# A change to a kernel

A Trainium2 kernel in raw Bass. Each change is traced through the code before it is run; then its result is given, and at the end why.

## The inputs

From the reference program:

~~~python
D_MODEL = 2048
BATCH = 1
SEQ = 512
DEPTH = 1
CTX_LEN = 256
GRID_W = 64
N_DIR = 2
D_MIX = D_MODEL
SSD_WIDTH = D_MIX // 2
GDN_WIDTH = D_MIX - SSD_WIDTH
SSD_HEAD_DIM = 64
SSD_HEADS = SSD_WIDTH // SSD_HEAD_DIM
SSD_GROUPS = 2
SSD_HEADS_PER_GROUP = SSD_HEADS // SSD_GROUPS
SSD_STATE = 128
SSD_CONV_DIM = SSD_WIDTH + 2 * SSD_GROUPS * SSD_STATE
GDN_HEAD_DIM = 128
GDN_HEADS = GDN_WIDTH // GDN_HEAD_DIM
GDN_CONV_DIM = 3 * GDN_WIDTH
CONV_K = 5
CHUNK = 128
EPS = 1e-6
OFF_XBC = D_MIX
OFF_DT = OFF_XBC + SSD_CONV_DIM
OFF_QKV = OFF_DT + N_DIR * SSD_HEADS
OFF_BETA = OFF_QKV + GDN_CONV_DIM
OFF_ALPHA = OFF_BETA + N_DIR * GDN_HEADS
IN_DIM = OFF_ALPHA + N_DIR * GDN_HEADS
DEPTH_2 = 2
N_MEM = 256
W_MEM = D_MODEL // 4
W_CONV = (D_MODEL - W_MEM) // 2
W_DIFF = D_MODEL - W_MEM - W_CONV
W_MIX = W_CONV + W_DIFF + W_MEM
CONV_GROUP_DIM = 128
CONV_GROUPS = W_CONV // CONV_GROUP_DIM
CONV_WIDTH = 3
DIFF_V_DIM = 128
DIFF_HALF_DIM = 64
MEM_HEAD_DIM = 128
def setup_inputs(seed=0):
    out = dict(first_inputs(seed))
    for name, value in second_inputs(seed + 1).items():
        if name != "x":
            out[name + "_2"] = value
    return out
def setup_inputs(seed=0):
    import zlib
    import numpy as np
    out = dict(_drawn_inputs(seed))
    spreads = {}
    factors = {'c_ctx': 3.634,
     'b_ada': 3.205,
     'conv_ssd_b': 5.177,
     'ssd_d': 3.224,
     'ssd_norm_w': 2.763,
     'gdn_norm_w': 4.775,
     'conv_b_2': 6.095,
     'diff_q_norm_g_2': 7.679,
     'diff_k_norm_g_2': 8.0,
     'lambda_k2_2': 5.373,
     'diff_head_norm_g_2': 7.5,
     'mem_norm_g_2': 8.0,
     'mem_q_norm_g_2': 8.0,
     'mem_k_norm_g_2': 8.0}
    for name, (base, spread) in spreads.items():
        noise = np.random.default_rng([zlib.crc32(name.encode()), seed]).standard_normal(out[name].shape)
        drawn = base * np.exp(spread * noise) if base else spread * noise
        out[name] = jnp.asarray(drawn.astype(out[name].dtype))
    for name, factor in factors.items():
        out[name] = (out[name] * factor).astype(out[name].dtype)
    return out
~~~

## The kernel

This version passes the check below. Parts that the changes do not touch are left out, as marked.

~~~python
import numpy as np
import concourse.bass as bass
from concourse import mybir
from contextlib import ExitStack
F32 = mybir.dt.float32
F32R = mybir.dt.float32r
BF16 = mybir.dt.bfloat16
ACT = mybir.ActivationFunctionType
ALU = mybir.AluOpType
AX = mybir.AxisListType
P = 128
D = 2048
KT = D // P
LAT, CTX = 512, 256
# ... lines 15 to 18 left out
SSD_W, SSD_H, SSD_P, SSD_N, SSD_G = 1024, 16, 64, 128, 2
# ... lines 20 to 31 left out
LAYERS = 2
W_CONV, W_DIFF, W_MEM = 768, 768, 512
IN2 = 4 * W_CONV + 4 * W_DIFF + 2 * W_MEM
MEMTOK = 256
DH, MH = W_DIFF // P, W_MEM // P
# ... lines 37 to 97 left out
    def sb(self, name, shape, dt=F32, side=None):
        return self.ctx.enter_context(self.nc.sbuf_tensor(f"{self.name}_{name}", shape, dt, side=side))
    def pb(self, name, n=512):
        return self.ctx.enter_context(self.nc.psum_tensor(f"{self.name}_{name}", [P, n], F32))
    def sem(self, name):
        self.sems.append(self.nc.alloc_semaphore(f"{self.name}_{name}"))
        return self.sems[-1]
# ... lines 105 to 136 left out
def front(nc, dr, cols, c_lat, ident, x_sb, rs, unit_stage, unit_loaded, obuf, kv_stored, sc):
# ... lines 138 to 143 left out
    NU = len(seq)
    assert NU == (NB + NK) * UN
    pe_order, held = [], []
    for i, (kind, b, u) in enumerate(seq):
# ... lines 148 to 169 left out
    with Phase(nc, "front") as ph:
# ... lines 171 to 178 left out
        mrs, ones = ph.sb("mrs", [P, MEMTOK]), ph.sb("ones", [P, P])
# ... lines 180 to 183 left out
        c_loaded, ones_loaded, cols_loaded, mem_loaded = *(ph.sem(n) for n in ("c_loaded", "ones_loaded", "cols_loaded")), [ph.sem(f"mem_loaded{q}") for q in range(4)]
# ... lines 185 to 196 left out
        with nc.Block() as block:
            @block.sync
            def _(sp):
# ... lines 200 to 205 left out
                sp.dma_start(cact[:], dr.cT).then_inc(c_loaded, 16)
                for q in range(4):
                    sp.dma_start(memT[:, 4 * q:4 * q + 4, :], dr.memT.rearrange("(k p) t -> p k t", p=P)[:, 4 * q:4 * q + 4, :]).then_inc(mem_loaded[q], 16)
                for i, (kind, b, u) in enumerate(seq):
# ... lines 210 to 214 left out
                    src = dr.w_ada[b, u] if kind == "a" else dr.w_kv[b, u]
                    sp.dma_start(stage[:, i % DEEP, :, :].rearrange("p k n -> p (k n)"), src).then_inc(w_loaded[i % DEEP], 16)
                    if i == 0:
                        sp.dma_start(ident[:], dr.consts[:, C_ID:C_ID + P]).then_inc(ones_loaded, 16)
                        sp.dma_start(ones[:], dr.consts[:, C_ONES:C_ONES + P]).then_inc(ones_loaded, 16)
# ... lines 220 to 231 left out
            def _(pe):
# ... lines 233 to 240 left out
                for i in pe_order:
# ... lines 242 to 274 left out
                    if i == XSUM_AT:
                        pe.wait_ge(x_added, KT)
                        pe.matmul(pst[0][:], ones[:], xsq[:, (KT - 1) % XBUF, 0:LAT], start=True, stop=True)
                        pe.matmul(pst[1][:, 0:CTX], ones[:], xsq[:, (KT - 1) % XBUF, LAT:TOK], start=True, stop=True).then_inc(x_summed, 1)
            @block.scalar
            def _(act):
                act.wait_ge(c_loaded, 16)
# ... lines 282 to 290 left out
                for i, (kind, b, u) in enumerate(seq):
# ... lines 292 to 299 left out
                    if i in square_at:
# ... lines 301 to 303 left out
                        act.activation(msq[:, q % 2, :, :], memT[:, 4 * q:4 * q + 4, :], ACT.Square).then_inc(m_squared, 1)
# ... lines 305 to 307 left out
                    if i in xsq_at:
# ... lines 309 to 312 left out
                        act.activation(xsq[:, k % XBUF, :], x_sb[:, k, :], ACT.Square).then_inc(x_squared, 1)
# ... lines 314 to 320 left out
            def _(dve):
# ... lines 322 to 335 left out
                for q in range(4):
                    dve.wait_ge(m_hi, q + 1)
                    at = slice(4 * q, 4 * q + 4)
                    dve.tensor_tensor(u_lo[:, at, :], memT[:, at, :], u_hi[:, at, :].bitcast(F32), ALU.subtract).then_inc(m_lo, 1)
# ... lines 340 to 400 left out
W_TILES = [("s", 0), ("B", 0), ("C", 0)] + [("x", n) for n in range(4)] + [("k", n) for n in range(8)] + [("B", 1), ("C", 1)] \
# ... lines 402 to 408 left out
    for t, (kind, n) in enumerate(W_TILES):
# ... lines 410 to 424 left out
class Handover:
    def __init__(self, ph, room):
        self.ph = ph
# ... lines 428 to 430 left out
        self.c_loaded, self.eps_ready = ph.sem("c_loaded"), ph.sem("eps_ready")
# ... lines 432 to 437 left out
        self.neg, self.strict, self.ones = (self.ph.sb(n, [P, w], side="right") for n, w in (("neg", 2 * P), ("strict", 2 * P), ("ones", P)))
# ... lines 439 to 449 left out
def project_and_scan(nc, dr, cols, c_lat, x, stage, w_loaded, wg, kv_stored, tq, ident, sc, early):
# ... lines 451 to 456 left out
    NU = len(seq)
# ... lines 458 to 462 left out
        return LAT if W_TILES[t][0] in ("q", "z") else TOK
# ... lines 464 to 471 left out
    evac_at = {last[t] + 4: t for t in range(len(W_TILES))}
# ... lines 473 to 488 left out
    norm_at = {max(i for i in sum_at if sum_at[i] // 4 == g) + 4: g for g in range(SSD_G)}
# ... lines 490 to 515 left out
    with Phase(nc, "proj") as ph:
# ... lines 517 to 520 left out
        cb, ones = ph.sb("cb", [P, LCH, P]), ph.sb("ones", [P, P])
# ... lines 522 to 542 left out
        tb, s1, s2, nb = (ph.pb(n) for n in ("tb", "s1", "s2", "nb"))
# ... lines 544 to 553 left out
        evacuated, taps_done, silu_done = ph.sem("evacuated"), ph.sem("taps_done"), ph.sem("silu_done")
        stored = [ph.sem(f"stored{j}") for j in range(OB)]
        zeroed, c_loaded, b_loaded, cum_loaded = ph.sem("zeroed"), ph.sem("c_loaded"), ph.sem("b_loaded"), ph.sem("cum_loaded")
# ... lines 557 to 562 left out
        squared, summed, var_ready, root_ready, y_out, y_stored = (
            ph.sem(n) for n in ("squared", "summed", "var_ready", "root_ready", "y_out", "y_stored"))
# ... lines 565 to 608 left out
        with nc.Block() as block:
            @block.sync
            def _(sp):
# ... lines 612 to 622 left out
                def load_gate(j):
                    if j == 0:
                        for n in range(2):
                            sp.wait_ge(kv_stored[n], 16 * LAYERS * 2 * W_MEM // 512)
# ... lines 627 to 630 left out
                def load_early():
                    def const(t, at, n):
                        sp.dma_start(t, dr.consts[:, at:at + n]).then_inc(early.c_loaded, 16)
# ... lines 634 to 648 left out
                for i in range(NU + TAIL):
# ... lines 650 to 653 left out
                    if i == 9:
                        sp.dma_start(ones[:], dr.consts[:, C_ONES:C_ONES + P]).then_inc(c_loaded, 16)
                        sp.dma_start(dsk[:], dr.ssd_d[0, :].partition_broadcast(P)).then_inc(c_loaded, 16)
# ... lines 657 to 660 left out
                    if i == 14:
                        sp.wait_ge(u_left, KT)
                        sp.dma_start(neg, dr.consts[:, C_NEG:C_NEG + 2 * P].rearrange("p (d q) -> p d q", d=2)).then_inc(c_loaded, 16)
# ... lines 664 to 676 left out
                    if i in store_at:
# ... lines 678 to 681 left out
                        else:
                            sp.wait_ge(evacuated, t + 1)
# ... lines 684 to 698 left out
            def _(pool):
                pool.wait_ge(c_loaded, 48)
# ... lines 701 to 740 left out
            def _(pe):
                def start_unit(i):
                    t, hu = seq[i]
                    if hu == 0 and t >= LEAD:
# ... lines 745 to 747 left out
                        else:
                            pe.wait_ge(evacuated, before + 1)
# ... lines 750 to 761 left out
                def turn(e):
# ... lines 763 to 770 left out
                    for c in chunks:
                        src = y[:, c, n % 4 * P:(n % 4 + 1) * P] if kind == "y" else target(t)[:, c * P:(c + 1) * P]
# ... lines 773 to 803 left out
                def sum_squares(n):
                    if n == 0:
                        pe.wait_ge(c_loaded, 48)
                    pe.wait_ge(squared, n + 1)
                    pe.matmul(s1[:], ones[:], tmp[:, n % 2, :], start=(n % 4 == 0), stop=(n % 4 == 3)).then_inc(summed, 1)
# ... lines 809 to 827 left out
                def early_sums():
                    pe.wait_ge(early.c_loaded, 64)
# ... lines 830 to 863 left out
            def _(act):
# ... lines 865 to 875 left out
                def evacuate(t):
# ... lines 877 to 879 left out
                    if kind == "s":
# ... lines 881 to 883 left out
                        act.drain().then_inc(evacuated, 1)
# ... lines 885 to 887 left out
                    if kind == "z":
                        act.activation(dst, lat_t[:], ACT.Silu).then_inc(evacuated, 1)
# ... lines 890 to 897 left out
                    op.then_inc(evacuated, 1)
# ... lines 899 to 924 left out
                def early_parts(i):
                    if i == early_square:
                        act.wait_ge(early.kc_loaded, 16)
                        act.wait_ge(g_summed, D // 512)
                        act.activation(csq, early.kT[:, :, LAT:TOK], ACT.Square).then_inc(early.kc_squared, 1)
# ... lines 930 to 941 left out
                    if i in early_decay_lat:
                        d, half = early_decay_lat[i]
# ... lines 944 to 957 left out
                for i in range(LEAD * W_U, NU + TAIL):
# ... lines 959 to 969 left out
                    if i in sum_at:
# ... lines 971 to 974 left out
                        act.activation(tmp[:, n % 2, :], zt[:, n % 4, :], ACT.Square).then_inc(squared, 1)
                    if i - 1 in norm_at:
                        act.wait_ge(var_ready, norm_at[i - 1] + 1)
# ... lines 978 to 980 left out
            def _(dve):
# ... lines 982 to 985 left out
                def left_u(k):
                    dve.wait_ge(u_rounded, k + 1)
                    dve.tensor_tensor(u_lo[:, k, :], x[:, k, :], u_hi[:, k, :].bitcast(F32), ALU.subtract).then_inc(u_left, 1)
                def taps(t):
                    dve.wait_ge(evacuated, t + 1)
# ... lines 991 to 1003 left out
                def decay(i):
                    if i == 14:
                        dve.wait_ge(evacuated, 1)
# ... lines 1007 to 1056 left out
                def take(e):
                    kind, n, part = e
                    dve.wait_ge(turned, turn_no[e] + 1)
                    if kind == "y":
                        dve.wait_ge(evacuated, tile_no["z", n] + 1)
# ... lines 1062 to 1094 left out
                def add_head(n, i):
# ... lines 1096 to 1100 left out
                    dve.tensor_tensor(at, at, nb[:, 0:LCH * SSD_P].rearrange("p (c e) -> p c e", c=LCH), ALU.add).then_inc(y_ready, 1)
# ... lines 1102 to 1113 left out
                def early_shift(n, chunks, loaded, shifted):
                    d, h = divmod(n, GDN_HG)
                    if n == 0:
                        dve.wait_ge(loaded, 32)
                        dve.wait_ge(early.c_loaded, 64)
# ... lines 1119 to 1144 left out
                for i in range(LEAD * W_U, NU + TAIL):
# ... lines 1146 to 1164 left out
                    if i in norm_at:
                        dve.wait_ge(summed, 4 * norm_at[i] + 4)
# ... lines 1167 to 1177 left out
def gdn(nc, dr, cols, tq, ident, pre):
# ... lines 1179 to 1228 left out
    with Phase(nc, "gdn") as ph:
        qT, kT, vT, E = ph.sb("qT", [P, HG, LAT]), pre.kT, pre.vT, pre.E
        zT = ph.sb("zT", [P, HG, LAT])
        sk, sq = ph.sb("sk", [P, HG, LAT]), ph.sb("sq", [P, HG, LAT])
# ... lines 1233 to 1235 left out
        level, ones, eps = pre.level, pre.ones, pre.eps
# ... lines 1237 to 1241 left out
        r, vn, vp, S, Sd = (ph.sb(n, [P, 2, GW]) for n in ("r", "vn", "vp", "S", "Sd"))
# ... lines 1243 to 1247 left out
        c_loaded, eps_ready, tt_zeroed = pre.c_loaded, pre.eps_ready, ph.sem("tt_zeroed")
# ... lines 1249 to 1290 left out
        with nc.Block() as block:
# ... lines 1292 to 1341 left out
            def _(pool):
                pool.wait_ge(c_loaded, 64)
# ... lines 1344 to 1392 left out
            def _(pe):
# ... lines 1394 to 1504 left out
                pe.wait_ge(c_loaded, 64)
# ... lines 1506 to 1533 left out
            def _(act):
# ... lines 1535 to 1596 left out
                def square_ctx(i):
# ... lines 1598 to 1600 left out
                    act.activation(sk[:, :, 0:CTX], kT[:, :, LAT:TOK], ACT.Square).then_inc(kc_squared, 1)
# ... lines 1602 to 1611 left out
                def square_k(i, half):
                    act.wait_ge(kl_loaded, 16 * (i + 1))
                    act.wait_ge(kc_unit, i + 1)
                    act.activation(sk[:, PAIRS[half], :], kT[:, PAIRS[half], 0:LAT], ACT.Square).then_inc(kl_squared, 1)
                def square_q(i, half):
# ... lines 1617 to 1619 left out
                    act.activation(sq[:, PAIRS[half], :], qT[:, PAIRS[half], :], ACT.Square).then_inc(q_squared, 1)
                def root(t, half, sem):
                    act.drain()
                    act.activation(t[:, PAIRS[half], :], t[:, PAIRS[half], :], ACT.Exp, scale=-0.5).then_inc(sem, 1)
                def square_o(i, n, half):
# ... lines 1625 to 1628 left out
                    for h in range(HG)[PAIRS[half]]:
                        op = act.activation(osq[:], o[:, ENDS[n], h * P:(h + 1) * P], ACT.Square, accum_out=var[:, n * HG + h:n * HG + h + 1])
# ... lines 1631 to 1636 left out
                def at_middle(i, t, v):
# ... lines 1638 to 1650 left out
                    if (t, v) == (1, 2):
                        root(sq, 0, q_root)
# ... lines 1653 to 1658 left out
                def at_end(i, t, v):
# ... lines 1660 to 1667 left out
                    if (t, v) == (1, 2):
                        root(sq, 1, q_root)
# ... lines 1670 to 1702 left out
                for pair in range(2):
                    for n in (2 * pair, 2 * pair + 1):
                        for half in range(2):
                            square_o(NG - 1, n, half)
                    root_o(NG - 1, 2 * pair, 2 * pair + 2)
            @block.vector
            def _(dve):
                dve.wait_ge(c_loaded, 64)
# ... lines 1711 to 1747 left out
                def unit_k(i, half):
                    dve.wait_ge(kl_root, 2 * i + half + 1)
                    part = PAIRS[half]
                    dve.tensor_tensor(kT[:, part, 0:LAT], kT[:, part, 0:LAT], sk[:, part, :], ALU.mult).then_inc(kl_unit, 1)
                def unit_q(i, half):
                    dve.wait_ge(q_root, 2 * i + half + 1)
                    part = PAIRS[half]
                    dve.tensor_tensor(qT[:, part, :], qT[:, part, :], sq[:, part, :], ALU.mult).then_inc(q_unit, 1)
# ... lines 1756 to 1771 left out
                def weighted_at(s, t, v):
# ... lines 1773 to 1775 left out
                    elif v < NS:
                        d, half = divmod(v - 1, 2)
                        weighted(s, d, range(HG)[PAIRS[half]])
# ... lines 1779 to 1839 left out
                for s in range(STEPS):
                    i, t = split_step(s)
                    for v in SLOTS:
                        shifts = SHIFTS[min(i, 1)].get((t, v), ())
# ... lines 1844 to 1861 left out
                        if i + 1 < NG:
                            for n in SHIFTS_NEXT.get((t, v), ()):
# ... lines 1864 to 1876 left out
                        if i + 1 < NG:
                            for n in CTX_SHIFTS.get((t, v), ()):
# ... lines 1879 to 1894 left out
TILES = []
for _h in range(DH):
    TILES += [("v", _h), ("q", _h), ("k", _h), ("g", _h)]
    if _h < MH:
        TILES += [("mq", _h), ("mg", _h)]
for _k in range(CT):
    TILES += [("c", _k), ("x", _k), ("s", _k), ("b", _k)]
N_IN = len(TILES)
TILES += [("o", _n) for _n in range(KT)]
# ... lines 1904 to 1906 left out
for _t in range(LEAD_TILES, len(TILES)):
# ... lines 1908 to 1911 left out
NU = len(UNITS)
# ... lines 1913 to 1916 left out
FIRST_COL |= {"mq": 4 * W_CONV + 4 * W_DIFF, "mg": 4 * W_CONV + 4 * W_DIFF + W_MEM}
# ... lines 1918 to 1920 left out
def weight_units(w_in, w_out):
    out = np.empty((LAYERS, NU, P, UK * P), w_in.dtype)
    for l in range(LAYERS):
        w_y = w_out[l][Y_ROWS]
        for j, (t, half) in enumerate(UNITS):
            kind, n = TILES[t]
            if j < LEAD_UNITS:
                rows = w_in[l][half * LEAD_K * P:(half + 1) * LEAD_K * P]
                two = [rows[:, FIRST_COL[TILES[t + m][0]] + TILES[t + m][1] * P:][:, 0:P].reshape(LEAD_K, P, P) for m in range(2)]
# ... lines 1930 to 1932 left out
            part = w[half * UK * P:(half + 1) * UK * P, c0:c0 + P]
# ... lines 1934 to 1941 left out
def layers(nc, dr, cols, c_lat, ident, rs, x, x_rs):
    NQ_ALL = LAYERS * NU
# ... lines 1944 to 1952 left out
    HEAD_AT = [next(j for j, (t, _) in enumerate(UNITS) if TILES[t] == ("v", h)) for h in range(DH)]
# ... lines 1954 to 1956 left out
    LAST = [LEAD_UNITS - 2 + t // 2 if t < LEAD_TILES else last_unit(t) for t in range(len(TILES))]
    evac_at, evac_a, evac_d = {}, {}, {}
    na = nd = 0
    for l in range(LAYERS):
        for t, (kind, _) in enumerate(TILES):
            beat = NU * l + (LAST[t + 1] if t == N_IN else LAST[t]) + 1 + (t in (0, 1, 2, 3))
            evac_at.setdefault(beat, []).append((l, t))
            na += kind in ("v", "g", "mg", "c", "s")
            nd += kind in ("q", "k", "mq", "x", "b", "o")
            evac_a[l, t], evac_d[l, t] = na, nd
    norms, norm_at = [], {}
    for l in range(LAYERS):
        at = [(7, "mk", 0), (11, "mk", 1)]
        for h in range(DH):
            at += [(HEAD_AT[h] + 4, "q", h), (HEAD_AT[h] + 6, "k", h), (HEAD_AT[h] + 15, "y", h)]
            if h < MH:
                at.append((HEAD_AT[h] + 10, "mq", h))
        if l < LAYERS - 1:
            at += [(max(LAST[N_IN + n], LAST[N_IN + 1]) + 1, "x", n) for n in range(KT)]
        for beat, kind, n in sorted(at):
            norm_at.setdefault(NU * l + beat, []).append(len(norms))
            norms.append((l, kind, n))
    with_log = [kind != "x" or n == KT - 1 for _, kind, n in norms]
    to_inv = [kind != "x" for _, kind, n in norms]
    def logs_before(e):
        return sum(with_log[:e])
    def invs_before(e):
        return sum(to_inv[:e])
    turns, turn_at = [], {}
    for l in range(LAYERS):
        at = [(7, "mv", 0), (8, "mv", 1)]
        for h in range(DH):
# ... lines 1989 to 1991 left out
        for beat, kind, n in sorted(at):
# ... lines 1993 to 1995 left out
    score_at = {NU * l + HEAD_AT[h] + 7 + b: (l, h, b) for l in range(LAYERS) for h in range(DH) for b in range(LCH)}
    mscore_at = {NU * l + HEAD_AT[m] + 12: (l, m) for l in range(LAYERS) for m in range(MH)}
    pv_at = {NU * l + HEAD_AT[h] + 10 + b: (l, h, b) for l in range(LAYERS) for h in range(DH) for b in range(LCH)}
    mpv_at = {NU * l + HEAD_AT[m] + 15 + g: (l, m, g) for l in range(LAYERS) for m in range(MH) for g in range(2)}
    y_at = {NU * l + HEAD_AT[h] + 16: (l, h) for l in range(LAYERS) for h in range(DH)}
    alibi_at = {NU * l + HEAD_AT[h] + 12: l * DH + h + 1 for l in range(LAYERS) for h in range(DH)}
    my_at = {NU * l + HEAD_AT[m] + 17: (l, m) for l in range(LAYERS) for m in range(MH)}
    with Phase(nc, "lay") as ph:
# ... lines 2004 to 2011 left out
        mk = room[:, 0:1024].rearrange("p (h m) -> p h m", h=MH)
# ... lines 2013 to 2017 left out
        sq = room[:, 6144:7168].rearrange("p (j t) -> p j t", j=2)
# ... lines 2019 to 2021 left out
        cross_sum, gated_sum, o_rs, var = (room[:, 8192 + 512 * j:8704 + 512 * j] for j in range(4))
        o_sum = x_rs
        o_sq, cross, gated = (four[:, j, :] for j in range(3))
        gacc = res[:, KT - NG:KT, :]
        gam, xsum = ph.sb("gam", [P, KT]), ph.sb("xsum", [P, LAT])
# ... lines 2027 to 2032 stand in the diff
        lamv, lamp = ph.sb("lamv", [P, 4, LAYERS * DIFF_HALF]), ph.sb("lamp", [P, 2, LAYERS * DIFF_HALF])
        lam, neglam = ph.sb("lam", [P, 2 * LAYERS]), ph.sb("neglam", [P, LAYERS])
        gain, eps = ph.sb("gain", [P, LAYERS]), ph.sb("eps", [P, 3])
        acc = [ph.pb(f"acc{j}") for j in range(2)]
        nb, sA, sB, tb, ob, om = (ph.pb(n) for n in ("nb", "sA", "sB", "tb", "ob", "om"))
        w_loaded = [ph.sem(f"w_loaded{j}") for j in range(DEEP)]
        hi_ready, lo_ready, unit_done = ph.sem("hi_ready"), ph.sem("lo_ready"), ph.sem("unit_done")
        u_made, u_rounded, u_left = (ph.sem(n) for n in ("u_made", "u_rounded", "u_left"))
        c_loaded, lam_loaded, mk_loaded, mv_loaded = (ph.sem(n) for n in ("c_loaded", "lam_loaded", "mk_loaded", "mv_loaded"))
# ... lines 2042 to 2047 stand in the diff
        turned, taken, pv_done, y_taken, y_done = (ph.sem(n) for n in ("turned", "taken", "pv_done", "y_taken", "y_done"))
        m_scored, m_max, m_exp, m_ready, mpv_done, my_done = (
            ph.sem(n) for n in ("m_scored", "m_max", "m_exp", "m_ready", "mpv_done", "my_done"))
        conv_done, added = ph.sem("conv_done"), ph.sem("added")
        y_loaded, y_rounded, y_left = [ph.sem(f"y_loaded{j}") for j in range(len(Y_PARTS))], ph.sem("y_rounded"), ph.sem("y_left")
# ... lines 2053 to 2058 left out
        eps_of = {"q": (1.0, 0), "k": (1.0 / DIFF_HALF, 1), "mq": (1.0, 2), "mk": (1.0 / P, 1), "y": (1.0 / P, 1), "x": (1.0 / D, 1)}
# ... lines 2060 to 2065 left out
        def wait_evacuated(eng, l, t):
            kind = TILES[t][0]
            if kind in ("v", "g", "mg", "c", "s"):
                eng.wait_ge(tile_a, evac_a[l, t])
            if kind in ("q", "k", "mq"):
                eng.wait_ge(squared, norms.index((l, *TILES[t])) + 1)
            if kind in ("x", "b", "o"):
                eng.wait_ge(tile_d, evac_d[l, t])
        with nc.Block() as block:
            @block.sync
            def _(sp):
# ... lines 2077 to 2099 left out
                for i in range(NQ_ALL):
# ... lines 2101 to 2103 left out
            def _(pool):
                def load_memory(l):
                    kv = dr.mkvT[l].rearrange("(k p) t -> p k t", p=P)
                    pool.dma_start(mk, kv[:, 0:MH, :]).then_inc(mk_loaded, 16)
# ... lines 2108 to 2113 left out
                def load_res(l, n):
                    src = dr.x1T if l == 0 else dr.x2T
# ... lines 2116 to 2119 left out
                    pool.dma_start(four[:, n % 4, :], src[n * P:(n + 1) * P, :]).then_inc(res_loaded[n % 4], 16)
                for t, at in ((half, C_HALF), (ones, C_ONES)):
                    pool.dma_start(t[:], dr.consts[:, at:at + P]).then_inc(c_loaded, 16)
# ... lines 2123 to 2133 left out
                for i in range(NQ_ALL + 1):
                    l, j = divmod(i, NU)
                    if i in alibi_at and alibi_at[i] < LAYERS * DH:
                        load_alibi(alibi_at[i])
                    if i in y_at:
# ... lines 2139 to 2143 left out
                        pool.wait_ge(tile_a, evac_a[yl, TILES.index(("g", h))])
                        pool.tensor_tensor(x[:, y_slot("d", h), :], ytmp, gate[:, h % 2, :], ALU.mult).then_inc(y_done, 1)
                    if l < LAYERS:
# ... lines 2147 to 2149 left out
                        if j == U_OUT + 2 and l + 1 < LAYERS:
                            pool.wait_ge(conv_done, CT * (l + 1))
                            load_memory(l + 1)
                    for tl, t in evac_at.get(i, ()):
                        if TILES[t][0] == "o":
                            n = TILES[t][1]
                            pool.wait_ge(added, KT * tl + n + 1)
                            dst = dr.x2T if tl < LAYERS - 1 else dr.out
                            pool.dma_start(dst[n * P:(n + 1) * P, :], x[:, n, :]).then_inc(x_stored, 16)
                            if n + 4 < KT:
                                load_res(tl, n + 4)
                pool.wait_ge(x_stored, 16 * KT * LAYERS)
            @block.tensor
            def _(pe):
                def first_use(l, t):
# ... lines 2165 to 2172 left out
                    elif l:
                        wait_evacuated(pe, l - 1, len(TILES) + before - LEAD_TILES)
# ... lines 2175 to 2218 left out
                def turn_gate():
                    pe.wait_ge(g_loaded, 16)
                    for n in range(KT):
                        mm = pe.matmul(tb[:, n:n + 1], gacc[:, n // 4, n % 4 * P:(n % 4 + 1) * P], ones[:, 0:1], start=True, stop=True)
                    mm.then_inc(g_turned, 1)
                def out_sums():
                    pe.wait_ge(o_added, KT - 1)
                    pe.matmul(nb[:], ones[:], o_sum[:], start=True, stop=False)
                    pe.wait_ge(cross_added, KT - 1)
                    pe.matmul(ob[:], ones[:], cross_sum, start=True, stop=False)
                    pe.wait_ge(o_squared, KT)
                    pe.matmul(nb[:], ones[:], o_sq, start=False, stop=True).then_inc(o_summed, 1)
                    pe.wait_ge(gated_added, KT - 1)
                    pe.wait_ge(gam_ready, 1)
                    pe.matmul(tb[:], ones[:], gated_sum, start=True, stop=False)
                    pe.wait_ge(o_crossed, KT)
                    pe.matmul(ob[:], ones[:], cross, start=False, stop=True)
                    pe.wait_ge(o_gated, KT)
# ... lines 2237 to 2249 stand in the diff
                        pe.wait_ge(taken, e)
                    if kind == "mv":
                        pe.wait_ge(mv_loaded, 16 * (l + 1))
                        for k in range(MH):
                            mm = pe.transpose(tb[:, k * P:(k + 1) * P], msc[:, k, n * P:(n + 1) * P], ident[:])
                    if kind == "v":
                        pe.wait_ge(tile_a, evac_a[l, TILES.index(("v", n))])
# ... lines 2257 to 2283 left out
                def mem_scores(l, m):
# ... lines 2285 to 2287 left out
                    for g, bank in enumerate((sA, sB)):
                        for b in range(2):
                            mm = pe.matmul(bank[:, b * MEMTOK:(b + 1) * MEMTOK], mqs[:, (2 * g + b) * P:(2 * g + b + 1) * P], mk[:, m, :],
# ... lines 2291 to 2310 left out
                def between(i):
                    for e in norm_at.get(i, ()):
                        if norms[e][1] != "x":
# ... lines 2314 to 2318 left out
                    for e in turn_at.get(i, ()):
# ... lines 2320 to 2324 left out
                pe.wait_ge(c_loaded, 32)
# ... lines 2326 to 2343 left out
                for l in range(LAYERS):
                    for e in norm_at.get(NU * l, ()):
                        if norms[e][1] == "x":
# ... lines 2347 to 2371 left out
            def _(act):
# ... lines 2373 to 2381 left out
                def take_out(n):
# ... lines 2383 to 2385 left out
                    act.activation(o_sq, o_bank(n)[:], ACT.Square).then_inc(o_squared, 1)
                    act.activation(res[:, n, :], o_bank(n)[:], ACT.Copy).then_inc(o_taken, 1)
                def square_gated(n):
                    act.wait_ge(gam_ready, 1)
                    act.wait_ge(o_taken, n + 1)
                    act.wait_ge(gated_added, n)
                    act.activation(gated, res[:, n, :], ACT.Square, scale=gam[:, n:n + 1]).then_inc(o_gated, 1)
# ... lines 2393 to 2399 stand in the diff
                    if kind in ("q", "k", "mq"):
                        act.wait_ge(tile_d, evac_d[l, t])
                        square(norms.index((l, kind, n)), src)
                    if kind == "v":
                        act.wait_ge(unit_done, NX + NU * l + LAST[t] + 1)
# ... lines 2405 to 2408 left out
                        act.activation(vT, src, ACT.Copy).then_inc(tile_a, 1)
                    if kind in ("g", "mg"):
# ... lines 2411 to 2415 left out
                        act.activation(gate[:, n % 2, :] if kind == "g" else mgate, src, ACT.Silu).then_inc(tile_a, 1)
                    if kind == "c":
                        act.wait_ge(unit_done, NX + NU * l + LAST[t] + 1)
                        act.wait_ge(my_done, MH * (l + 1))
                        if n:
                            act.wait_ge(tile_d, evac_d[l, TILES.index(("x", n - 1))])
                        act.activation(cbuf, src, ACT.Copy).then_inc(tile_a, 1)
                    if kind == "s":
                        act.wait_ge(unit_done, NX + NU * l + LAST[t] + 1)
                        act.wait_ge(conv_done, CT * l + n)
                        act.activation(sbuf, src, ACT.Silu).then_inc(tile_a, 1)
                    if kind == "o" and l < LAYERS - 1:
                        act.wait_ge(added, KT * l + n + 1)
                        square(norms.index((l, "x", n)), x[:, n, :])
                def invert(e):
                    l, kind, n = norms[e]
                    scale, at = eps_of[kind]
                    act.wait_ge(normed, e + 1)
                    out = inv if kind != "x" else x_rs
                    if kind != "x":
                        act.wait_ge(inv_used, invs_before(e))
                    act.activation(out[:], nb[:], ACT.Ln, bias=eps[:, at:at + 1], scale=scale).then_inc(logged, 1)
# ... lines 2438 to 2471 left out
                def round_u(c, ks):
                    l = c // 2
                    for k in ks:
                        if c % 2 == 0:
                            act.wait_ge(u_made, KT * l + k + 1)
                            src = four[:, k % 4, :]
                            if k == 0:
                                act.wait_ge(unit_done, NX + NU * l)
                        else:
# ... lines 2481 to 2487 left out
                            src = x[:, k, :]
                        act.activation(u_hi[:, k, :], src, ACT.Copy).then_inc(u_rounded, 1)
# ... lines 2490 to 2508 left out
                act.activation(o_rs, nb[:], ACT.Ln, bias=eps[:, 1:2], scale=1.0 / D).then_inc(o_logged, 1)
# ... lines 2510 to 2516 left out
                for k in range(KT):
                    round_u(0, [k])
                    for j in LEAD_SPLITS.get(k, ()):
                        if j > LEAD:
                            split(j)
                for i in range(NQ_ALL + 1):
                    l, j = divmod(i, NU)
                    for tl, t in evac_at.get(i, ()):
                        evacuate(tl, t)
                    for e in norm_at.get(i, ()):
                        if norms[e][1] == "y":
                            nl, _, h = norms[e]
                            act.wait_ge(pv_done, LCH * (nl * DH + h + 1))
                            square(e, ob[:])
                        if norms[e][1] == "mk":
                            nl, _, n = norms[e]
                            act.wait_ge(mk_loaded, 16 * (nl + 1))
                            square(e, mk[:, 2 * n:2 * n + 2, :].rearrange("p h m -> p (h m)"))
                    for e in norm_at.get(i - 1, ()) if i % NU != 1 else ():
                        if with_log[e]:
                            invert(e)
                    if i % NU == 0 or i % NU == 1:
                        for e in norm_at.get(i - i % NU, ()):
                            if i % NU == 0 and norms[e][1] == "x":
                                invert(e)
                            if i % NU == 1 and norms[e][1] != "x":
                                invert(e)
                    for e in turn_at.get(i - 1, ()):
                        take(e)
                    if j == 0 and 0 < l < LAYERS:
                        for k in range(KT):
                            round_u(2 * l, [k])
                            for n in LEAD_SPLITS.get(k, ()):
                                split(i + n)
                    if j + LEAD >= LEAD_UNITS and i + LEAD < NQ_ALL:
# ... lines 2552 to 2559 left out
                    if l < LAYERS:
# ... lines 2561 to 2565 left out
            def _(dve):
                def split(i):
                    g = NX + i
                    dve.wait_ge(hi_ready, g + 1)
                    dve.tensor_tensor(wlo[:, g % SLOTS, :, :], stage[:, g % DEEP, :, :], whi[:, g % SLOTS, :, :].bitcast(F32), ALU.subtract)\
                        .then_inc(lo_ready, 1)
                def left_of_y(k):
                    dve.wait_ge(y_rounded, k + 1)
                    dve.tensor_tensor(u_lo[:, k, :], x[:, k, :], u_hi[:, k, :].bitcast(F32), ALU.subtract).then_inc(y_left, 1)
# ... lines 2575 to 2617 left out
                def evacuate(l, t):
                    kind, n = TILES[t]
                    src = bank_of(t)[:]
                    done = NX + NU * l + LAST[t] + 1
                    if kind == "q":
# ... lines 2623 to 2627 left out
                        dve.tensor_scalar(qs, src, cols[:, COL["diff_q_norm_g_2"] + l:COL["diff_q_norm_g_2"] + l + 1], None, ALU.mult).then_inc(tile_d, 1)
                    if kind == "k":
# ... lines 2630 to 2634 left out
                        dve.tensor_scalar(ks, src, cols[:, COL["diff_k_norm_g_2"] + l:COL["diff_k_norm_g_2"] + l + 1], None, ALU.mult).then_inc(tile_d, 1)
                    if kind == "mq":
                        dve.wait_ge(unit_done, done)
                        dve.wait_ge(m_scored, 2 * (l * MH + n))
                        dve.tensor_scalar(mqs, src, cols[:, COL["mem_q_norm_g_2"] + l:COL["mem_q_norm_g_2"] + l + 1], None, ALU.mult).then_inc(tile_d, 1)
                    if kind == "x":
                        dve.wait_ge(unit_done, done)
                        dve.wait_ge(tile_a, evac_a[l, TILES.index(("c", n))])
                        dve.tensor_tensor(ubuf, src, cbuf, ALU.mult).then_inc(tile_d, 1)
# ... lines 2644 to 2654 left out
                    if kind == "b":
                        dve.wait_ge(unit_done, done)
                        dve.drain()
                        dve.tensor_tensor(x[:, y_slot("c", n), :], src, zbuf, ALU.mult).then_inc(tile_d, 1)
                        dve.drain().then_inc(conv_done, 1)
                    if kind == "o":
                        dve.wait_ge(unit_done, done)
# ... lines 2662 to 2667 stand in the diff
                    if n == 0:
                        dve.tensor_copy(xsum[:], sq[:, e % 2, :]).then_inc(normed, 1)
                    else:
                        dve.drain()
                        dve.tensor_tensor(xsum[:], xsum[:], sq[:, e % 2, :], ALU.add).then_inc(normed, 1)
                def scale(e):
                    l, kind, n = norms[e]
                    dve.wait_ge(inv_ready, invs_before(e) + 1)
                    if kind in ("q", "k", "mq"):
                        dst = {"q": qs, "k": ks, "mq": mqs}[kind]
                        dve.wait_ge(tile_d, evac_d[l, TILES.index((kind, n))])
                        dve.tensor_tensor(dst, dst, inv, ALU.mult).then_inc({"q": q_ready, "k": k_ready, "mq": mq_ready}[kind], 1)
                    if kind == "mk":
                        at = mk[:, 2 * n:2 * n + 2, :].rearrange("p h m -> p (h m)")
# ... lines 2682 to 2725 left out
                def mem_out(l, m):
                    dve.wait_ge(mpv_done, 2 * (l * MH + m) + 2)
                    dve.wait_ge(tile_a, evac_a[l, TILES.index(("mg", m))])
                    dve.tensor_tensor(x[:, y_slot("m", m), :], om[:], mgate, ALU.mult).then_inc(my_done, 1)
                def make_u(l, ks):
                    g0 = COL["norm_g_2"] + l * KT
                    for k in ks:
# ... lines 2733 to 2735 left out
                        if k:
                            dve.wait_ge(u_rounded, 2 * KT * l + k)
                            dve.tensor_tensor(u_lo[:, k - 1, :], four[:, (k - 1) % 4, :], u_hi[:, k - 1, :].bitcast(F32), ALU.subtract).then_inc(u_left, 1)
                def left_y(l, ks):
                    for k in ks:
                        dve.wait_ge(u_rounded, 2 * KT * l + KT + k + 1)
                        dve.tensor_tensor(u_lo[:, k, :], x[:, k, :], u_hi[:, k, :].bitcast(F32), ALU.subtract).then_inc(u_left, 1)
# ... lines 2743 to 2754 left out
                dve.tensor_tensor(rs[:, 0:LAT], rs[:, 0:LAT], rs[:, 0:LAT], ALU.mult)
                dve.drain()
                dve.reciprocal(rs[:, 0:LAT], rs[:, 0:LAT])
                for g in range(1, NX):
                    split(g + LEAD - NX)
                    if g in o_at:
# ... lines 2761 to 2766 stand in the diff
                make_var()
                add_out(0)
                split(LEAD)
                add_out(1)
                dve.wait_ge(x_rs_ready, 1)
                for k in range(KT + 1):
# ... lines 2773 to 2776 left out
                    for j in LEAD_SPLITS.get(k, ()):
                        if j > LEAD:
                            split(j)
                for i in range(NQ_ALL + 1):
                    l, j = divmod(i, NU)
                    for tl, t in evac_at.get(i, ()):
                        evacuate(tl, t)
                    if i - 1 in score_at:
                        maxima(*score_at[i - 1])
                    if i - 1 in mscore_at:
                        mem_maxima(*mscore_at[i - 1])
                    for e in norm_at.get(i - 1, ()):
                        if to_inv[e]:
# ... lines 2790 to 2795 stand in the diff
                            make_u(1, [k])
                            for n in LEAD_SPLITS.get(k, ()):
                                split(i + n)
                    if j + LEAD >= LEAD_UNITS and i + LEAD < NQ_ALL:
                        split(i + LEAD)
# ... lines 2801 to 2806 left out
                    if i == 5:
# ... lines 2808 to 2811 left out
                        dve.tensor_reduce(lam[:], lamp[:].rearrange("p n (l e) -> p (n l) e", l=LAYERS), AX.X, ALU.add).then_inc(lam_sum, 1)
                    if i == 6:
                        dve.wait_ge(lam_exp, 1)
                        dve.tensor_tensor(neglam[:], lam[:, LAYERS:2 * LAYERS], lam[:, 0:LAYERS], ALU.subtract)
                        dve.drain()
                        for n in range(LAYERS):
# ... lines 2818 to 2822 left out
                    if l < LAYERS:
# ... lines 2824 to 2829 left out
SCRATCH = {"zT": (D, LAT),
           "qT": (GDN_W, LAT), "kvT": (2 * GDN_W, TOK), "arow": (NSMALL, TOK), "yT": (D, LAT), "x1T": (D, LAT), "x2T": (D, LAT),
           "mkvT": (LAYERS, 2 * W_MEM, MEMTOK), "gate_sums": (D // 512, P, 512)}
# ... lines 2833 to 2875 left out
~~~

## The check

Each version is built for the chip and then run in the instruction-level simulator with its race detector on. The run must end, and the outputs must be finite and agree with the reference within bounds. A version can fail by a data race, a semaphore race, a deadlock, NaN or inf, wrong values, a read of memory that it has not written, or a refusal by the build. The simulator fills memory that was never written with NaN and refuses most reads of bytes that still belong to an earlier tile.

## Change 1, to the kernel above

~~~diff
--- before.py
+++ after.py
@@ -2027,6 +2027,8 @@
         cbuf, ubuf = (msc[:, 2 * j:2 * j + 2, :].rearrange("p b m -> p (b m)") for j in range(2))
         zbuf, sbuf = mPT[:, 0, :], mPT[:, 1, :]
         ones, half = ph.sb("ones", [P, P]), ph.sb("half", [P, P])
+        ones_r, half_r = ph.sb("ones_r", [P, P], F32R), ph.sb("half_r", [P, P], F32R)
+        sq_hi, sq_lo = ph.sb("sq_hi", [P, 2, LAT], F32R), ph.sb("sq_lo", [P, 2, LAT], F32R)
         mx, nmx, rc = ph.sb("mx", [P, 3, 2]), ph.sb("nmx", [P, 3, 2]), ph.sb("rc", [P, 2])
         mmx, nmmx, mrc = ph.sb("mmx", [P, LCH]), ph.sb("nmmx", [P, LCH]), ph.sb("mrc", [P, LCH])
         sums, msums = ph.sb("sums", [P, LAYERS * DH * LCH, 2]), ph.sb("msums", [P, LAYERS * MH, LCH])
@@ -2042,6 +2044,7 @@
         alibi_loaded, res_loaded, x_stored = ph.sem("alibi_loaded"), [ph.sem(f"res_loaded{j}") for j in range(4)], ph.sem("x_stored")
         eps_ready, lam_sum, lam_exp = ph.sem("eps_ready"), ph.sem("lam_sum"), ph.sem("lam_exp")
         tile_a, tile_d = ph.sem("tile_a"), ph.sem("tile_d")
+        mats_ready, sq_left = ph.sem("mats_ready"), ph.sem("sq_left")
         squared, normed, logged, inv_ready, inv_used = (ph.sem(n) for n in ("squared", "normed", "logged", "inv_ready", "inv_used"))
         rs_ready, mk_ready, q_ready, k_ready, mq_ready = (ph.sem(n) for n in ("rs_ready", "mk_ready", "q_ready", "k_ready", "mq_ready"))
         scored, score_read, max_ready, exp_done, p_ready = (ph.sem(n) for n in ("scored", "score_read", "max_ready", "exp_done", "p_ready"))
@@ -2237,13 +2240,19 @@
                     pe.matmul(tb[:], ones[:], gated, start=False, stop=True).then_inc(cross_done, 1)
                 def sum_squares(e):
                     l, kind, n = norms[e]
-                    mat = half if kind in ("q", "k") else ones
                     pe.wait_ge(logged, logs_before(e))
                     if kind == "x":
                         pe.wait_ge(normed, e)
                         pe.matmul(nb[:], ones[:], xsum[:], start=True, stop=False)
+                        pe.wait_ge(squared, e + 1)
+                        pe.matmul(nb[:], ones[:], sq[:, e % 2, :], start=False, stop=True).then_inc(normed, 1)
+                        return
+                    mat = half_r if kind in ("q", "k") else ones_r
+                    pe.wait_ge(mats_ready, 1)
                     pe.wait_ge(squared, e + 1)
-                    pe.matmul(nb[:], mat[:], sq[:, e % 2, :], start=(kind != "x"), stop=True).then_inc(normed, 1)
+                    pe.matmul(nb[:], mat[:], sq_hi[:, e % 2, :], start=True, stop=False)
+                    pe.wait_ge(sq_left, invs_before(e) + 1)
+                    pe.matmul(nb[:], mat[:], sq_lo[:, e % 2, :], start=False, stop=True).then_inc(normed, 1)
                 def turn(e):
                     l, kind, n = turns[e]
                     if e:
@@ -2393,7 +2402,10 @@
                 def square(e, src):
                     if e >= 2:
                         act.wait_ge(normed, e - 1)
-                    act.activation(sq[:, e % 2, :], src, ACT.Square).then_inc(squared, 1)
+                    op = act.activation(sq[:, e % 2, :], src, ACT.Square)
+                    if to_inv[e]:
+                        op = act.activation(sq_hi[:, e % 2, :], src, ACT.Square)
+                    op.then_inc(squared, 1)
                 def evacuate(l, t):
                     kind, n = TILES[t]
                     src = bank_of(t)[:]
@@ -2662,6 +2674,9 @@
                         dve.wait_ge(res_loaded[n % 4], 16 * (KT // 4 * l + n // 4 + 1))
                         dve.tensor_tensor(x[:, n, :], src, four[:, n % 4, :], ALU.add).then_inc(tile_d, 1)
                         dve.drain().then_inc(added, 1)
+                def left_of_square(e):
+                    dve.wait_ge(squared, e + 1)
+                    dve.tensor_tensor(sq_lo[:, e % 2, :], sq[:, e % 2, :], sq_hi[:, e % 2, :].bitcast(F32), ALU.subtract).then_inc(sq_left, 1)
                 def add_square_of_x(e):
                     n = norms[e][2]
                     dve.wait_ge(squared, e + 1)
@@ -2761,6 +2776,9 @@
                         add_square(o_at[g])
                     if g == GAMMA:
                         make_gamma()
+                        dve.wait_ge(c_loaded, 32)
+                        dve.tensor_copy(half_r[:], half[:])
+                        dve.tensor_copy(ones_r[:], ones[:]).then_inc(mats_ready, 1)
                     if g in cross_at:
                         cross_out(cross_at[g])
                 cross_out(KT - 1)
@@ -2790,6 +2808,12 @@
                             scale(e)
                         elif norms[e][2] < KT - 1:
                             add_square_of_x(e)
+                    for tl, t in evac_at.get(i, ()):
+                        if TILES[t][0] in ("q", "k", "mq"):
+                            left_of_square(norms.index((tl, *TILES[t])))
+                    for e in norm_at.get(i, ()):
+                        if norms[e][1] in ("y", "mk"):
+                            left_of_square(e)
                     if i == NU:
                         dve.wait_ge(rs_ready, 1)
                         for k in range(KT + 1):
~~~

### Trace

1. Hunks in order.
 - Tiles: `ones_r`, `half_r` (512 B per partition each) and `sq_hi`, `sq_lo` ([P, 2, LAT], 4096 B each), all F32R.
 - Semaphores `mats_ready` and `sq_left`.
 - PE `sum_squares`: kind "x" keeps the old pair of matmuls. Other kinds run two F32R matmuls into `nb`, the second after `pe.wait_ge(sq_left, invs_before(e) + 1)`.
 - ACT `square`: a second Square into `sq_hi` for `to_inv[e]`, with the increment of `squared` moved to the last op.
 - DVE `left_of_square`: `sq_lo = sq - sq_hi`, incrementing `sq_left`.
 - DVE at GAMMA: copies of `half` and `ones`, incrementing `mats_ready`.
 - DVE main loop: `left_of_square` at the evacuation beat for q, k, mq and at the norm beat for y, mk.

2. Space. Growth is 2 × 512 + 2 × 4096 = 9216 B per partition. Sizes of `room`, `four`, `res` and others are left out, so no total can be formed.

3. Operands. The subtraction takes F32 `sq` and `sq_hi` bitcast to F32, two SBUF inputs, and writes SBUF. It has the form of `left_of_y`. Both operands of each new matmul are F32R and the output is fp32 `nb`. The pair is start=True, stop=False, then start=False, stop=True, so one accumulation group. Nothing illegal shows.

4. Constants. Are `ones_r` and `half_r` written before use? DVE waits `c_loaded` 32, which is the two pool loads at 16 each and so the full total. It then copies both and increments on the second. PE waits `mats_ready` 1. Nothing printed rewrites either tile.

5. Does the second Square read a bank that PE may already overwrite? For q, k and mq the reuse test is `eng.wait_ge(squared, norms.index(...) + 1)`, and `squared` now comes after the second Square. The DVE read of that bank is before `tile_d`, which ACT waits on. The full count of `squared` therefore still covers both reads.

6. Reuse of `sq`, `sq_hi`, `sq_lo` slot e % 2. ACT waits `normed` e - 1 before overwriting, so norms up to e - 2 are summed. Their sum waited `sq_left`, whose DVE op reads `sq` and `sq_hi`. That argument holds only if the count in `sq_left` means the right norm, which is the next question.

7. Beats of the first head. The offsets `HEAD_AT[h] + 4` for q and `+ 6` for k fit two units per tile, so UK is 8. A lead unit holds two tiles (`for m in range(2)`), so LEAD_K is 4, and four lead tiles take 16/4 × 2 = 8 units. `LAST` gives 6 for v and q, 7 for k and g. With `+ 1 + (t in (0, 1, 2, 3))`, q0 is evacuated at beat 8 and k0 at beat 9. Tile 4, mq0, follows in units 8 and 9, so it is evacuated at beat 10. The lines that build `UNITS` are left out; this is the order that the printed formulas imply.

8. Norm beats. ACT runs `invert` one beat after the norm beat and needs the q0 square first, so `HEAD_AT[0] + 5` must be at least 8. The value that matches the other heads is 4 (lines 1954 to 1956, which could set it, are left out). Then norms sort as mk0 at 7 (e=0), q0 at 8 (1), k0 at 10 (2), mk1 at 11 (3), mq0 at 14 (4). Even with 3, mq0 is at 13, after mk1.

9. Order of squares on ACT: mk0 beat 7, q0 8, k0 9, mq0 10, mk1 11. So e=4 is squared before e=3. Does that not break the old code, where `sum_squares(3)` waits `squared` 4, a value that mq0's square reaches? It does not: `pe.wait_ge(logged, logs_before(e))` asks for logged 3. The third log is `invert(2)`, which ACT issues in beat 11 after mk1's square in the same beat. ScalarE is strict FIFO, and the log follows the square. The constant is thus resolved: `logged` carries the order.

10. Now `sq_left`. DVE in beat 10 runs `left_of_square(4)` and waits `squared` 5. Could that hang? ACT reaches mk1's square at beat 11 after its beat 10 work; nothing printed there needs later DVE work, and mk1's wait `normed` 2 is long met. So `squared` reaches 5 and DVE proceeds, writing `sq_lo[:, 0, :]`. `sq_left` goes 1, 2, 3 for mk0, q0, k0, then 4 for mq0.

11. PE at beat 11, `sum_squares(3)`, waits `invs_before(3) + 1` = 4. That value is reached by mq0's increment. The matmul then reads `sq_lo[:, 1, :]`. The write of that slot for mk1 is `left_of_square(3)`, in DVE's beat 11, after the rest of beat 10 (a split), then evacuation, maxima and `scale(2)`. It is the fifth increment.

12. Does another wait close it? `logged` 3 orders ACT's ops, and `squared` 4 orders a Square; neither follows the DVE op. `normed` and `mats_ready` are earlier. So PE's read and DVE's write of `sq_lo[:, 1, :]` are unordered. The bytes there are q0's remainder (e=1), so they are initialised and the first symptom is not NaN. The same pattern returns in layer 1.

13. Later heads: q1 16/16, k1 18/18, mq1 22/22 (evacuation/norm), y0 at 19. Evacuation and norm beats agree, so count and norm agree. For kind "x", only the old path runs. The fault is confined to mk1 against mq0.

14. Weighing. Constants, banks and operand types close; a hang at beat 10 does not follow from printed lines. The remaining fault is `sq_left` used as an index though DVE issues norm 4 before norm 3, with no guard like `logged`. It rests partly on inferred unit order. The forecast is an unordered PE read against a DVE write of `sq_lo`, a data race, reported before any value comparison.

Verdict before the run: it fails with a data race (chance of passing: 21 in 100).

### Result

The version failed with a data race.

~~~text
RaceCondition: Single-core race (core 0)
WRITE(lay_sq_lo) without proper synchronization with prior op READ(lay_sq_lo) which is PE instruction #9899, but this WRITE is only synchronized with PE instructions through #9873.
Prior Instruction I-19303 :  PE Matmult wait:S[lay_sq_left]>=4 out=[dt.float32@lay_nb_set:[[512, 128], [1, 512]]] in=[dt.float32r@lay_sq_lo_set+512:[[1024, 128], [1, 512]], dt.float32r@lay_ones_r_set:[[128, 128], [1, 128]]] start_tensor_calc=False stop_tensor_calc=True tile_size=(128, 128) tile_position=(0, 0)  update:S[lay_normed]++1
Current Instruction I-30542 : DVE TensorTensor wait:S[lay_squared]>=4 out=[dt.float32r@lay_sq_lo_set+512:[[1024, 128], [1, 512]]] in=[dt.float32@lay_room_set+6656:[[10240, 128], [1, 512]], dt.float32@lay_sq_hi_set+512:[[1024, 128], [1, 512]]] op=AluOpType.subtract  update:S[lay_sq_left]++1
~~~

## Trying a fix

Steps 11 and 12 found it: PE #9899 waits `lay_sq_left` >= 4 and reads offset 512, while the DVE write there waits `lay_squared` >= 4. Both counts must follow the order in which squares and remainders are made, so both numbers are now tabulated from those beats.

~~~diff
--- before.py
+++ after.py
@@ -1979,4 +1979,15 @@
     with_log = [kind != "x" or n == KT - 1 for _, kind, n in norms]
     to_inv = [kind != "x" for _, kind, n in norms]
+    square_order = []
+    for beat in range(LAYERS * NU + 1):
+        for tl, t in evac_at.get(beat, ()):
+            kind, n = TILES[t]
+            if kind in ("q", "k", "mq"):
+                square_order.append(norms.index((tl, kind, n)))
+            if kind == "o" and tl < LAYERS - 1:
+                square_order.append(norms.index((tl, "x", n)))
+        square_order += [e for e in norm_at.get(beat, ()) if norms[e][1] in ("y", "mk")]
+    square_no = {e: p + 1 for p, e in enumerate(square_order)}
+    left_no = {e: sum(to_inv[m] for m in square_order[:square_no[e]]) for e in square_order}
     def logs_before(e):
         return sum(with_log[:e])
@@ -2250,7 +2261,7 @@
                     mat = half_r if kind in ("q", "k") else ones_r
                     pe.wait_ge(mats_ready, 1)
-                    pe.wait_ge(squared, e + 1)
+                    pe.wait_ge(squared, square_no[e])
                     pe.matmul(nb[:], mat[:], sq_hi[:, e % 2, :], start=True, stop=False)
-                    pe.wait_ge(sq_left, invs_before(e) + 1)
+                    pe.wait_ge(sq_left, left_no[e])
                     pe.matmul(nb[:], mat[:], sq_lo[:, e % 2, :], start=False, stop=True).then_inc(normed, 1)
                 def turn(e):
@@ -2676,5 +2687,5 @@
                         dve.drain().then_inc(added, 1)
                 def left_of_square(e):
-                    dve.wait_ge(squared, e + 1)
+                    dve.wait_ge(squared, square_no[e])
                     dve.tensor_tensor(sq_lo[:, e % 2, :], sq[:, e % 2, :], sq_hi[:, e % 2, :].bitcast(F32), ALU.subtract).then_inc(sq_left, 1)
                 def add_square_of_x(e):
~~~

`square_no` and `left_no` replay the printed beats, so mk1 asks for the fifth square and fifth remainder, mq0 for the fourth. The write is then ordered before PE's read, and `normed` still guards slot reuse. No new wait cycle shows: the DVE work before mk1's remainder needs only earlier sums. The risks are left-out lines, a later fault in layer 1 that the race hid, and an unseen PE wait; these weigh moderately. Chance of passing: 82 in 100.

The patched version passed the check.

The run confirms that the patched version has neither the race nor a hang under the check; it was not run on a chip. The patch cures the fault and gives up nothing of the change. The `square_no` waits were not tested apart from `left_no`. "Both counts must follow the order" is too strict: with the old numbers DVE had already waited for five squares at mq0's remainder, before mk1's, and PE's read of mk1's `sq_hi` follows `logged` 3. In the printed code only the `sq_left` count left an access unordered. "needs only earlier sums" is false: DVE's `split` waits `hi_ready` and mq0's evacuation `unit_done`. `wait_evacuated` still uses the norm index on `squared`, for mq0 one square later than needed.

## Why change 1 failed

A wait that alone orders an item must ask at least for the count that its producer reaches at that item. PE asked for 4 at mk1, whose remainder makes the fifth increment. Before the change, `logged` protected PE through ACT's program order; nothing similar follows the DVE subtraction. A chip could give a wrong result too: the Trainium skill (Trainium Architecture — The Big Picture) says that engines run in parallel and synchronise only through semaphores, so PE could add q0's old remainder.

The trace in hindsight. The forecast was right, by the right cause. Steps 9 to 11 decided it.

Step 11 has a false detail: before `left_of_square(3)` it places "then evacuation, maxima and `scale(2)`". With the trace's own `HEAD_AT[0]` of 4, the first `score_at` beat is 11, so maxima start at beat 12. mq0 is evacuated at 10 and mg0 at 12, so beat 11 has no evacuation either. Of the three, `scale(2)` alone stands there.

Steps 7 and 8 rested on left-out lines for `UNITS` and `HEAD_AT`. The message supports their outcome: count 4, slot 1 and `ones_r` fit e=3. The failing run got past beat 10's wait for `squared` 5 as far as the race. The patched version builds its counts from the kernel's own tables, so its pass does not rest on the inferred beats.

To carry over. When a new per-item semaphore is waited on by an item's index in a sorted list, list the order in which the producer engine issues the items and compare counts. A wait that covers the same mismatch on an older semaphore covers only the operations that are ordered before the increment that it counts.
